# A change to a kernel

A Trainium2 kernel in raw Bass. Each change is traced through the code before it is run; then its result is given, and at the end why.

## The inputs

From the reference program:

~~~python
D_MODEL = 1024
BATCH = 1
SEQ = 512
DEPTH = 2
CHUNK = 64
Q_BLOCK = 128
D_MIX = D_MODEL
N_GROUPS = 4
GROUP_WIDTH = D_MIX // N_GROUPS
HEAD_DIM = 64
GROUP_HEADS = GROUP_WIDTH // HEAD_DIM
MLA_Q_LORA = D_MODEL // 4
MLA_KV_LORA = D_MODEL // 8
MLA_NOPE = HEAD_DIM
MLA_ROPE = HEAD_DIM // 2
MLA_V = HEAD_DIM
ROPE_BASE = 10000.0
DIFF_QK = HEAD_DIM // 2
IDX_HEADS = 8
IDX_DIM = 32
TOPK_MAX = 256
CONV_WIDTH = 3
NUM_BUCKETS = 32
MAX_DISTANCE = 128
N_BIAS_HEADS = 2 * GROUP_HEADS + GROUP_HEADS
NORM_EPS = 1e-6
NEG = -1e30
IN_COLS = sum(w for _, w in IN_SPLITS)
DEPTH_2 = 1
MIX_WIDTH = D_MODEL
N_HEADS = MIX_WIDTH // HEAD_DIM
N_HEADS_B = N_HEADS // 4
N_HEADS_A = N_HEADS - N_HEADS_B
WIDTH_A = N_HEADS_A * HEAD_DIM
WIDTH_B = N_HEADS_B * HEAD_DIM
DILATED_PATTERNS = ((128, 1), (512, 4), (2048, 16))
DIL_BLOCK = 128
MOBA_BLOCK = 256
MOBA_TOPK = 3
MOBA_QCHUNK = 64
N_MEM = 256
CROSS_HEADS = 4
CROSS_HEAD_DIM = D_MODEL // CROSS_HEADS
REL_BUCKETS = 32
def setup_inputs(seed=0):
    out = dict(first_inputs(seed))
    for name, value in second_inputs(seed + 1).items():
        if name != "x":
            out[name + "_2"] = value
    return out
def setup_inputs(seed=0):
    import zlib
    import numpy as np
    out = dict(_drawn_inputs(seed))
    spreads = {}
    factors = {'mla_qa_g': 8.0,
     'mla_kva_g': 7.48,
     'g_out_b_2': 3.321,
     'g_cross_2': 8.0,
     'g_mem_2': 8.0,
     'g_ffn2_2': 3.751}
    for name, (base, spread) in spreads.items():
        noise = np.random.default_rng([zlib.crc32(name.encode()), seed]).standard_normal(out[name].shape)
        drawn = base * np.exp(spread * noise) if base else spread * noise
        out[name] = __import__('jax').numpy.asarray(drawn.astype(out[name].dtype))
    for name, factor in factors.items():
        out[name] = (out[name] * factor).astype(out[name].dtype)
    return out
~~~

## The kernel

This version passes the check below. Parts that the changes do not touch are left out, as marked.

~~~python
from contextlib import ExitStack
import numpy as np
import concourse.bass as bass
from concourse import mybir
P = 128
S = 512
D = 1024
KC = D // P
NT = S // P
NQB = S // P
DEPTH = 2
CHUNK = 64
# ... lines 13 to 15 left out
MEM = 256
# ... lines 17 to 20 left out
RING = 4
SLOT = 8 * P
LAYER_SLOTS = 44
# ... lines 24 to 40 left out
STREAM = ("QI0", "QI1", "KI", "KR", "CQ0", "CQ1", "CKV", "BQ0", "BQ1", "BK0", "BK1", "SQ0", "SQ1", "SK0", "SK1",
          "VT0", "VT1", "VT2", "VT3", "GT0", "GT1", "GT2", "GT3", "UQ", "UK", "UV", "GT4", "GT5", "GT6", "GT7",
          "DB0", "DB1", "DC0", "DC1", "DH0", "DH1") + tuple(f"OUT{c}" for c in range(KC))
TAKE = ("QI0", "QI1", "KR", "KI", "CQ0", "CQ1", "CKV", "BQ0", "BK0", "VT0", "BQ1", "BK1", "VT1", "UK", "UV", "UQ",
        "GT0", "GT1", "GT2", "GT3", "DB0", "VT2", "DB1", "VT3", "SQ0", "SK0", "SQ1", "SK1", "DC0", "DC1",
        "GT4", "GT5", "DH0", "DH1", "GT6", "GT7") + tuple(f"OUT{c}" for c in range(KC))
FILLERS = ("BQ1", "VN0", "BK1", "VT1", "UK0", "UQ0", "UK1", "UQ1", "UV0", "UQ2", "UV1", "UQ3", "GT0", "VN1", "GT1", "GT2", "GT3",
           "DB0", "VT2", "DB1", "VN2", "VT3", "SQ0", "SK0", "VN3", "SQ1", "SK1", "SS0", "DC0", "SR0", "DC1", "SR1",
           "GT4", "GT5", "DH0", "DH1", "GT6", "GT7")
JOBS = ("QI0", "QI1", "KR", "CQ0", "CQ1", "CKV", "BQ0", "BK0", "VT0") + tuple(n for n in FILLERS if n[:2] not in ("VN", "UK", "UV")) \
    + tuple(f"OUT{c}" for c in range(KC))
JOB = {name: n for n, name in enumerate(JOBS)}
# ... lines 53 to 56 left out
SLOT_OF = {name: i for i, name in enumerate(TAKE)}
SLOT_JOB = [JOB[{"UQ": "UQ3", "UK": "UQ1", "UV": "UQ3", "KI": "KR"}.get(name, name)] for name in TAKE]
# ... lines 59 to 64 left out
MIX_WINDOWS = (
    ("Q1", "K1", "VT1"),
# ... lines 67 to 75 left out
GROUP_B = 2
MIX_GUESTS = {"Q1": {2: "VN0", 4: "MT0"}, "K1": {4: "MT1"}, "VT1": {4: "MT2"}, "Q2": {1: "VN1", 4: "MT3"},
# ... lines 78 to 85 left out
MIX_JOB = {name: FFN1_JOB + FFN_JOBS + n for n, name in enumerate(MIX_JOBS)}
# ... lines 87 to 124 left out
for _n in range(2, LAYER_SLOTS + 2):
    if is_split(_n):
        PREP.setdefault({RAW[-1] + 1: "UK1", RAW[-1] + 2: "UQ2"}.get(_n, JOBS[SLOT_JOB[half_before(_n)]]), []).append(_n)
# ... lines 128 to 133 left out
LATENT_AT = ((2, 5), (2, 7), (3, 1))
IDX_OF = [[4 * m + g for m, (job, k) in enumerate(IDX_AT) if job == i for g in range(4)] for i in range(len(IDX_JOBS))]
# ... lines 136 to 141 stand in the diff
def step_qb(s):
    return QB_ORDER[s // 2 % 4 if s < B_STEPS else s % 4]
# ... lines 144 to 154 left out
def fill_plan():
    pieces = []
    for name in FILLERS:
# ... lines 158 to 174 left out
END = {name: s for s, fills in enumerate(PLAN) for name, k in fills}
ENDED = [[name for name in FILLERS if END[name] == s] for s in range(FILL_STEPS)]
O_STEP = (10, 18, 22, 26, 32, 34)
# ... lines 178 to 192 left out
Y_HIGH = {0: C_STEP, 1: O_STEP[3] + 1, 2: END["SR0"] + 1, 3: END["SR1"] + 1, 4: O_STEP[4] + 1, 5: O_STEP[5],
          6: max(END["GT6"], END["DH0"]) + 3, 7: max(END["GT7"], END["DH1"]) + 3}
Y_ORDER = sorted(range(KC), key=lambda c: (Y_HIGH[c], c))
# ... lines 196 to 248 left out
def build(nc, x, wstream, params, gains, tab1, tab2, hot1, hot2, rope, ident_in, mem, lines1, lines2, out):
    ctx = ExitStack()
    with ctx:
# ... lines 252 to 259 left out
        def sem(name):
            return ctx.enter_context(nc.semaphore(name))
# ... lines 262 to 265 left out
        turned = [bank("turned0"), bank("turned1")]
# ... lines 267 to 269 left out
        whi = sb("whi", [P, 2, SLOT])
# ... lines 271 to 275 left out
        R = sb("R", [P, S])
        ident = sb("ident", [P, P])
        ones = sb("ones", [P, P])
        prob = sb("prob", [P, 4, S])
        sq = prob
        pT = sb("pT", [P, 4, S])
# ... lines 282 to 292 left out
        ms = sb("ms", [P, 16])
# ... lines 294 to 310 left out
        yhi = over("yhi", "arena", [P, KC, S], at[0])
# ... lines 312 to 332 left out
        wT = pT[0:8, 1, :]
        at[0] = 0
        xnat = view(NT, D)
# ... lines 336 to 359 left out
        wload = [sem(f"wload{s}") for s in range(RING)]
        hi_ready = sem("hi_ready")
        lo_ready, pool_lo_ready = sem("lo_ready"), sem("pool_lo_ready")
# ... lines 363 to 369 stand in the diff
        bias1_masked, zero2_set, gain2_ready = sem("bias1_masked"), sem("zero2_set"), sem("gain2_ready")
        job_done = sem("job_done")
# ... lines 372 to 378 left out
        hh_ready, h_ready = sem("hh_ready"), sem("h_ready")
        last_ready, gnext_ready = sem("last_ready"), sem("gnext_ready")
        idx_hi_ready, idx_lo_ready = sem("idx_hi_ready"), sem("idx_lo_ready")
        idx_done = sem("idx_done")
        kw_ready, kidx_out, kidx_moved = sem("kw_ready"), sem("kidx_out"), sem("kidx_moved")
        relu_ready, idx_added = sem("relu_ready"), sem("idx_added")
        topk_step = sem("topk_step")
        mask_ready, cbias_ready = sem("mask_ready"), sem("cbias_ready")
        bhi_ready, b_ready, chi_ready, c_ready = sem("bhi_ready"), sem("b_ready"), sem("chi_ready"), sem("c_ready")
        krope_moved, krope_step, kA_ready = sem("krope_moved"), sem("krope_step"), sem("kA_ready")
# ... lines 389 to 399 left out
        x_bank = (proj[0], proj[1], turned[0], turned[1], score[0], score[1], opsum[0], opsum[1])
# ... lines 401 to 420 left out
        B_PARTS = {"BQ0": (bqT, bq_hi, bq_lo), "BK0": (bkT, bk_hi, bk_lo), "BQ1": (bqT, bq_hi, bq_lo), "BK1": (bkT, bk_hi, bk_lo)}
        C_PARTS = {"SQ0": (cqT, cq_hi, cq_lo), "SK0": (ckT, ck_hi, ck_lo), "SQ1": (cqT, cq_hi, cq_lo), "SK1": (ckT, ck_hi, ck_lo)}
        B_NAMES, C_NAMES = list(B_PARTS), list(C_PARTS)
        UNITS = layer_units()
        cbias_users = [a for a, u in enumerate(UNITS) if u[0] == "C" and u[2]]
# ... lines 426 to 439 left out
        def wait_out(eng, L, *names):
            for b in range(2):
                last = max((JOB[name] for name in names if bank_of(L, name) == b), default=None)
                if last is not None:
                    eng.wait_ge(job_free[b], uses(L, JOBS[last]) + 1)
# ... lines 445 to 464 left out
        final_bank = [proj[FINAL_JOB % 2], proj[1 - FINAL_JOB % 2], score[0], score[1], opsum[0], opsum[1], turned[1],
                      proj[FINAL_JOB % 2]]
        def x_turned(eng, c):
            if c < 2:
                eng.wait_ge(job_done, XT_JOB + c + 1)
            else:
                eng.wait_ge(xt_done, c - 1)
        block = ctx.enter_context(nc.Block())
        @block.sync
        def _(sp):
            for n, (tab, hot, heads) in enumerate(((tab1, hot1, N_B1), (tab2, hot2, N_B2))):
                sp.dma_start(tabbuf[0:34, n, 0:heads], tab).then_inc(tab_loaded[n], 16)
# ... lines 477 to 490 stand in the diff
            def load(n, s):
                src = wstream[n] if isinstance(n, int) else wstream[bass.ds(n, 1)].rearrange("a p n -> p (a n)")
                sp.dma_start(ring[:, s, :], src).then_inc(wload[s], 16)
            for L in range(DEPTH):
                for i in range(LAYER_SLOTS):
                    sp.wait_ge(job_done, layer_job(L, JOBS[SLOT_JOB[i]]) + 1)
                    to = L * LAYER_SLOTS + i + RING
                    load(to - to % LAYER_SLOTS + TAKE_FROM[to % LAYER_SLOTS] if to < FFN1_AT else to, i % RING)
            def load_v(n):
                u, block = (stream_of(n) - PAIR_AT - 4 * KC) % 2, stream_of(n) // 2 * 2
                assert (PAIR_AT + 4 * KC) % 2 == 0
                src = bass.AP(wstream.tensor, block * P * SLOT + u * 4 * P, [[SLOT, P], [P * SLOT, 2], [1, 4 * P]])
                sp.dma_start(ring[:, n % RING, :].rearrange("p (b n) -> p b n", b=2), src).then_inc(wload[n % RING], 16)
            def load2(first, last):
                for n in range(first, last):
                    if n + RING < N_SLOTS:
                        slot_used(sp, n)
# ... lines 508 to 511 left out
            def load_ffn(n0, j0):
                with sp.Fori(0, FC // 2) as i:
                    for s in range(4):
                        sp.wait_ge(job_done, i * 4 + (j0 + s + 1))
                        load(i * 4 + (stream_of(n0) + s + RING), s)
                load2(n0 + 2 * FC, n0 + FFN_SLOTS)
            def load_bias2(heads):
                for h in heads:
                    sp.dma_start(bias2[:, h, :], bass.AP(lines2.tensor, h * FW, [[1, P], [1, S]])).then_inc(bias2_loaded, 16)
            load_bias2(range(B2_EARLY))
            load_ffn(FFN1_AT, FFN1_JOB)
            sp.wait_ge(job_done, FFN1_JOB + FFN_JOBS)
            load_bias2(range(B2_EARLY, N_B2))
            sp.dma_start(memnat, mem.rearrange("(t p) d -> p t d", p=P)).then_inc(mem_loaded, 16)
            load2(PAIR_AT, FFN2_AT)
            load_ffn(FFN2_AT, FFN2_JOB)
            for n in range(8):
                t, half = n // 2, n % 2
                sp.wait_ge(onat_ready[half], t + 1)
                sp.dma_start(out[t * P:(t + 1) * P, half * S:(half + 1) * S], onat[:, t, half * S:(half + 1) * S])\
                    .then_inc(out_saved, 16)
            sp.wait_ge(out_saved, 16 * 8)
        @block.gpsimd
        def _(pool):
            pool.memset(ones[:, :], 1.0).then_inc(ones_set, 1)
            pool.memset(halves[:, :], 0.0).then_inc(ones_set, 1)
            pool.memset(mhalf[:, :], -0.5).then_inc(ones_set, 1)
            pool.wait_ge(ones_set, 3)
            pool.memset(halves[0:HD, 0:1], 1.0).then_inc(ones_set, 1)
            pool.memset(halves[HD:P, 1:2], 1.0).then_inc(ones_set, 1)
            def root(n):
                pool.tensor_tensor(ms[:, 0:n], ms[:, 0:n], mhalf[:, 0:n], ALU.pow).then_inc(root_ready, 1)
            def make_low(s, h, count):
                pool.wait_ge(hi_ready, count)
# ... lines 546 to 549 left out
            def add_square(ready, count, c):
# ... lines 551 to 553 left out
                pool.tensor_tensor(sq[:, 3, :], sq[:, 0, :] if c == 1 else sq[:, 3, :], sq_last if c == KC - 1 else sq[:, c % 3, :],
                                   ALU.add).then_inc(sq_added, 1)
# ... lines 556 to 558 left out
            pool.wait_ge(ones_set, 5)
# ... lines 560 to 567 left out
            def layer(L):
# ... lines 569 to 591 left out
                for h in range(4):
                    pool.tensor_tensor(kA[rows, h, :], krope[rows, 0, :], krope[rows, 1, :], ALU.add).then_inc(kA_ready, 1)
                pool.wait_ge(kA_ready, L * 4 + 4)
                def q_rope(h, low):
# ... lines 596 to 600 left out
                    pool.tensor_tensor(qA[rows, h, :], qA[rows, h, :], swq[rows, h, :], ALU.add).then_inc(qA_ready, 1)
                    pool.wait_ge(qA_ready, L * 4 + (h + 1))
                def low_b(name):
                    src, hi, lo = B_PARTS[name]
                    n, pair = B_NAMES.index(name), int(name[2])
                    pool.wait_ge(bhi_ready, L * 4 + (n + 1))
                    pool.tensor_tensor(rounded(lo[:, pair, :]), src[:, pair, :], hi[:, pair, :], ALU.subtract).then_inc(b_ready, 1)
                    pool.wait_ge(b_ready, L * 4 + (n + 1))
                def low_c(name):
                    src, hi, lo = C_PARTS[name]
                    n, pair = C_NAMES.index(name), int(name[2])
                    pool.wait_ge(chi_ready, L * 4 + (n + 1))
                    pool.tensor_tensor(rounded(lo[:, pair, :]), src[:, pair, :], hi[:, pair, :], ALU.subtract).then_inc(c_ready, 1)
                def c_bias(a):
# ... lines 615 to 621 left out
                    pool.tensor_tensor(cbias[:, n % 4, 0:width(qb)], index[:, qb - 1, 0:width(qb)],
                                       rising(bias1[:, 8 + 2 * pair + h, :], width(qb)), ALU.add).then_inc(cbias_ready, 1)
# ... lines 624 to 638 left out
            def add_both(L):
                for c in range(1, KC):
# ... lines 641 to 646 left out
                    pool.tensor_tensor(sqg[0], sqg[0], sqg_of(c), ALU.add).then_inc(sqg_added, 1)
# ... lines 648 to 665 left out
            for s in range(MIX_FILLED):
                if s - 2 in O2_STEP and O2_STEP[s - 2] == GROUP_B - 1:
                    pool.wait_ge(o2sq_ready, GROUP_B)
                    pool.tensor_tensor(o2sqB[:, 0, :], o2sqB[:, 0, :], o2sqB[:, 1, :], ALU.add).then_inc(o2B_added, 1)
                if s - 2 in O2_STEP and O2_STEP[s - 2] > GROUP_B:
# ... lines 671 to 674 left out
                    pool.tensor_tensor(o2sq[:, 0, :], o2sq[:, 0, :], o2sq[:, 1, :], ALU.add).then_inc(o2sq_added, 1)
# ... lines 676 to 685 left out
            norm_root(SPREAD_NO[R_FFN2])
            add_squares(N_FINAL)
# ... lines 688 to 693 stand in the diff
                    j = BIAS_JOB + 2 * n + half
                    if j >= 2:
# ... lines 696 to 700 left out
            for tok in range(NT):
                pe.wait_ge(x_loaded[tok], 16)
                for c in range(KC):
                    if tok == 0 and c < 2:
                        pe.wait_ge(job_free[c], XT_JOB // 2)
                    mm = pe.transpose(x_bank[c][:, tok * P:(tok + 1) * P], xnat[:, tok, c * P:(c + 1) * P], ident[:, :])
                    if tok == NT - 1:
                        mm.then_inc(job_done if c < 2 else xt_done, 1)
            pe.wait_ge(ones_set, 5)
            def add_squares(to, col, chunk, first=False, blocks=NT, weights=None):
                w = ones[:, 0:1] if weights is None else weights
                n = w.shape[1]
                for t in range(blocks):
                    mm = pe.matmul(to[:, col + n * t:col + n * (t + 1)], chunk[:, t * P:(t + 1) * P], w,
                                   start=(first and t == 0), stop=False, skip_group_check=True)
                return mm
            def norm_sum(n):
                pe.wait_ge(sq_added, (n - 1) * (KC - 1) + (KC - 1))
                add_squares(turned[0], 0, sq[:, 3, :], True).then_inc(sum_done, 1)
            def spread_roots(to, factors, rows=P, row0=0, blocks=NT):
                for t in range(blocks):
                    mm = pe.matmul(to[row0:row0 + rows, t * P:(t + 1) * P], ones[:, 0:rows], factors[:, t, :],
                                   start=True, stop=True)
                return mm
            def norm_spread(r):
                pe.wait_ge(spread_ready, r + 1)
                spread_roots(turned[1], spread[0]).then_inc(spread_done, 1)
            def products(b, s, h, blocks, hi, lo, rhs, first=True, last=True, there=None):
                for n, k in enumerate(blocks):
# ... lines 730 to 732 left out
                    for p, (w, v) in enumerate(((whi[:, h, cols], hi), (whi[:, h, cols], lo), (wlo[:, s, cols], hi))):
                        mm = pe.matmul(b, rounded(w), rounded(rhs(v, k)), start=(first and n == 0 and p == 0),
                                       stop=(last and n == len(blocks) - 1 and p == 2))
                return mm
            def chunk_of(v, k):
                return v[:, k, :]
            def first_job(b):
                pe.wait_ge(job_free[0], XT_JOB // 2 + 1)
                for k in range(KC + LOW_LAG):
                    if k < KC:
                        cols = slice(k * P, (k + 1) * P)
                        pe.wait_ge(h_ready, k + 1)
                        for v in (hhi, hlo):
# ... lines 746 to 753 left out
            for L in range(DEPTH):
# ... lines 755 to 777 left out
                def raw_slot(name):
                    i = SLOT_OF[name]
                    pe.wait_ge(wload[i % RING], L * (16 * LAYER_SLOTS // RING) + 16 * (i // RING + 1))
                    return ring[:, i % RING, :]
                def turn_v(n):
# ... lines 783 to 786 left out
                        pe.wait_ge(o_free[n - 2], L * 3 + 1)
                    for t in range(NT):
                        mm = pe.transpose(V_BANK[n][:, t * P:(t + 1) * P], vstage[:, n % 2, t * P:(t + 1) * P], ident[:, :])
                    mm.then_inc(v_turned, 1)
                def turn_w(k):
                    if k == 4:
                        wait_out(pe, L, "KR")
                        for t in range(NT):
                            mm = pe.matmul(opsum[0][:, 8 * t:8 * (t + 1)], wT[:, t * P:(t + 1) * P], ident[0:8, 0:8],
                                           start=True, stop=True)
                        mm.then_inc(wi_turned, 1)
                def spread_there(k):
                    if k == SPREAD_CHUNK:
                        if L == 0:
                            pe.wait_ge(xt_out, 1)
# ... lines 802 to 807 left out
                if L == 0:
                    pe.wait_ge(xt_out, 2)
                    pe.wait_ge(xt_out2, 4)
                in_job("KR")
                in_job("CQ0", turn_w)
                def idx_quad(n):
# ... lines 814 to 818 left out
                    for p, (q, k) in enumerate(((idx_hi, idx_hi), (idx_hi, idx_lo), (idx_lo, idx_hi))):
# ... lines 820 to 826 left out
                for n, name in enumerate(IDX_JOBS):
                    for k in range(KC):
# ... lines 829 to 831 left out
                        if (n, k) in LATENT_AT:
                            c = LATENT_AT.index((n, k))
                            pe.wait_ge(latsq_ready, L * 3 + (c + 1))
                            mm = add_squares(turned[0], NT * (c // 2), sq[:, c, :], c == 0)
                            if c == 2:
                                mm.then_inc(latsum_done, 1)
                for k in range(KC):
                    in_chunk("VT0", k)
                    if k == 0:
                        pe.wait_ge(spread_ready, L * LAYER_ROOTS + (R_LATENT + 1))
                        spread_roots(turned[1], spread[0][:, 0:NT, :])
                        spread_roots(turned[0], spread[0][:, NT:2 * NT, :]).then_inc(spread_done, 1)
# ... lines 844 to 857 left out
                def up_v(half):
                    w, b = raw_slot("UV"), opsum[1]
                    pe.wait_ge(up_out, L * 4 + 2 + half)
                    for t in range(2):
                        tok = (2 * half + t) * P
# ... lines 863 to 974 left out
                def out_chunks(c, chunks, wait=False):
# ... lines 976 to 980 left out
                    mm = products(proj[bank_of(L, name)][:, :], i % RING, half_of(i), chunks, yhi, ylo, chunk_of,
                                  first=(chunks[0] == Y_ORDER[0]), last=(chunks[-1] == Y_ORDER[-1]),
                                  there=(lambda k: pe.wait_ge(y_ready, L * KC + (Y_ORDER.index(k) + 1))) if wait else None)
# ... lines 984 to 998 left out
            def h_there(norm):
                def there(k):
# ... lines 1001 to 1003 left out
                    if norm == N_FIRST and k == SUM_CHUNK:
                        pe.wait_ge(sq_added, (norm - 1) * (KC - 1) + (KC - 1))
                        add_squares(turned[0], 0, sq[:, 3, :]).then_inc(sum_done, 1)
                        pe.wait_ge(sqg_ready, DEPTH * (KC - 1) + 1)
                        add_squares(turned[0], NT, sqg_of(KC - 1)).then_inc(sumg_done, 1)
# ... lines 1009 to 1012 left out
            def spread_there(r):
                def there(k):
                    if k == (SPREAD_CHUNK if r != R_FIRST else SPREAD_CHUNK + 1):
                        norm_spread(r)
                        if r == R_FIRST:
                            spread_roots(turned[0], spread[0][:, NT:2 * NT, :]).then_inc(R1_ready, 1)
# ... lines 1019 to 1054 left out
            def kv_chunk(name, k):
# ... lines 1056 to 1068 left out
                else:
                    u, t = n % 2, k // 4
                    kk, tok = 4 * u + k % 4, slice(t * P, (t + 1) * P)
# ... lines 1072 to 1185 left out
            for k in range(KC):
# ... lines 1187 to 1193 left out
                if k == 5:
                    pe.wait_ge(o2sq_ready, KC)
                    add_squares(turned[0], 0, sq[:, 0, :]).then_inc(o2sum_done, 1)
# ... lines 1197 to 1200 left out
            spread_roots(turned[0], spread[0][:, NT:2 * NT, :]).then_inc(spread_done, 1)
# ... lines 1202 to 1261 left out
            for n in range(8):
# ... lines 1263 to 1265 left out
                if n == 1:
                    pe.wait_ge(sq_added, (N_FINAL - 1) * (KC - 1) + (KC - 2))
                    add_squares(turned[0], 0, sq[:, 3, :], True)
                    pe.wait_ge(sq_ready, (N_FINAL - 1) * KC + KC)
                    add_squares(turned[0], 0, sq_last).then_inc(sum_done, 1)
# ... lines 1271 to 1278 left out
        def _(act):
            for t in range(NT):
                act.dma_start(xnat[:, t, :], x[t * P:(t + 1) * P, :]).then_inc(x_loaded[t], 16)
                if t == 0:
                    act.dma_start(ident[:, :], ident_in).then_inc(ident_loaded, 16)
            act.dma_start(par[:, :], params[0]).then_inc(par_loaded, 16)
# ... lines 1285 to 1291 stand in the diff
                    j = BIAS_JOB + 2 * n + half
                    act.wait_ge(job_done, j + 1)
                    act.activation(linebuf[0:heads, n, half * (FW // 2):(half + 1) * (FW // 2)],
                                   proj[j % 2][0:heads, 0:FW // 2], ACT.Copy, scale=-1.0).then_inc(job_free[j % 2], 1)
                square_x(n)
# ... lines 1297 to 1300 left out
            def high(src, dst, ready, scale=1.0):
                act.activation(rounded(dst), src, ACT.Copy, scale=scale).then_inc(ready, 1)
            def make_high(s, h, half=None):
                if half is None:
                    high(ring[:, s, :], whi[:, h, :], hi_ready)
                elif half == 0:
                    act.activation(rounded(whi[:, h, 0:SLOT // 2]), ring[:, s, 0:SLOT // 2], ACT.Copy)
                else:
                    high(ring[:, s, SLOT // 2:SLOT], whi[:, h, SLOT // 2:SLOT], hi_ready)
            def make_high2(n, half=None):
                if half != 1:
                    act.wait_ge(wload[n % RING], 16 * (n // RING + 1))
                    slot_used(act, half_before(n))
                make_high(n % RING, half_of(n), half)
            def high_h(c, gain_ap):
                high(xT[:, c, :], hhi[:, c, :], hh_ready, gain_ap)
            def copy_R(spreads):
                act.wait_ge(spread_done, spreads)
                act.activation(R[:, :], turned[1][:, :], ACT.Copy).then_inc(R_ready, 1)
            def softmax_exp(n, i, W, total=None):
                act.wait_ge(min_ready, n)
                act.activation(prob[:, i, 0:W], prob[:, i, 0:W], ACT.Exp, bias=negmax[:, i:i + 1], scale=-1.0,
                               accum_out=rowsum[:, i:i + 1] if total is None else total).then_inc(exp_ready, 1)
            def copy_turned(g, W, turns, pvs):
                act.wait_ge(turn_done, turns)
# ... lines 1326 to 1337 stand in the diff
                if c >= 4:
                    act.wait_ge(sqg_added, L * (KC - 2) + (c - 3))
# ... lines 1340 to 1342 left out
            for L in range(DEPTH):
# ... lines 1344 to 1346 left out
                def prepare_after(name):
                    for i in PREP.get(name, ()):
                        act.wait_ge(wload[i % RING], L * (16 * LAYER_SLOTS // RING) + 16 * (i // RING + 1))
                        act.wait_ge(job_done, layer_job(L, JOBS[SLOT_JOB[half_before(i)]]) + 1)
                        if i == SLOT_OF["KR"]:
                            at = SLOT_OF["KI"]
                            act.wait_ge(wload[at], L * (16 * LAYER_SLOTS // RING) + 16)
# ... lines 1354 to 1357 left out
                        make_high(i % RING, half_of(i))
                act.wait_ge(wload[1], L * (16 * LAYER_SLOTS // RING) + 16)
                act.wait_ge(job_done, layer_job(L, "QI0"))
                make_high(1, 1)
                if L == 0:
                    act.wait_ge(h_ready, KC)
                    for c in range(4, KC):
                        act.activation(xT[:, c, :], x_bank[c][:, :], ACT.Copy).then_inc(xt_out2, 1)
                copy_R(L * 2 + 1)
                for n, name in enumerate(("QI0", "QI1")):
# ... lines 1368 to 1370 left out
                prepare_after("KR")
# ... lines 1372 to 1376 left out
                wait_out(act, L, "KR")
# ... lines 1378 to 1409 left out
                def copy_up_q(h):
                    name = f"UQ{h}"
                    src = take(name)
                    act.activation(qA[0:96, h, :], src[0:96, :], ACT.Copy, scale=-(96 ** -0.5))
                    act.activation(swq[HD:HD + 32, h, :], src[96:P, :], ACT.Copy, scale=-(96 ** -0.5)).then_inc(job_free[bank_of(L, name)], 1)
# ... lines 1415 to 1445 left out
                for s in range(LAST_STEP):
                    if 2 <= s < FILL_STEPS:
                        for g in step_groups(s - 2):
# ... lines 1449 to 1452 left out
                            act.activation(pT[:, g % 4, 0:W], turned[g % 2][:, 0:W], ACT.Copy).then_inc(turn_out, 1)
# ... lines 1454 to 1500 left out
            act.wait_ge(wload[1], 16 * (FFN1_AT // RING + 1))
# ... lines 1502 to 1504 left out
            def ffn(j0, n0, f, norm):
# ... lines 1506 to 1516 left out
                def prepare_up(i, s):
                    act.wait_ge(wload[(s + 2) % RING], i * 16 + 16 * ((n0 + s + 2) // RING + 1))
# ... lines 1519 to 1536 left out
            def kv_copy(n):
                j = MIX_JOB[f"KV{n}"]
                act.wait_ge(job_done, j + 1)
                if n < KC:
                    dst, src = ckT2[:, n, :], proj[j % 2][:, 0:MEM]
                else:
                    dst = cv2[:, :, (n - KC - 1) * P:(n - KC + 1) * P]
                    src = proj[j % 2][:, :].rearrange("p (t c) -> p t c", c=MEM)
                act.activation(dst, src, ACT.Copy).then_inc(job_free[j % 2], 1)
# ... lines 1546 to 1587 left out
            def square_heads(p):
# ... lines 1589 to 1591 left out
                to = o2sqB[:, p, :] if p < GROUP_B else sq[:, 0, :] if p == KC - 1 else o2sq[:, min(p - GROUP_B, 1), :]
                act.activation(to, yT[:, PAIR_ORDER[p], :], ACT.Square).then_inc(o2sq_ready, 1)
# ... lines 1594 to 1663 left out
            for t in range(NT):
                act.wait_ge(final_turned, 2 * t + 1)
                act.activation(onat[:, t, 0:S], final_bank[2 * t][:, :], ACT.Copy, scale=ms[:, t:t + 1]).then_inc(onat_ready[0], 1)
            act.wait_ge(par_loaded, 16 * (DEPTH + 1))
        @block.vector
        def _(dve):
            def make_low(s, h, count):
                dve.wait_ge(hi_ready, count)
# ... lines 1672 to 1678 left out
            def low_y(count, c, high=yhi2):
                dve.wait_ge(y_hi, count)
                dve.tensor_tensor(rounded(ylo[:, c, :]), yT[:, c, :], high[:, c, :], ALU.subtract).then_inc(y_ready, 1)
            def mean_squares(src, parts):
                for to, src_at, n, size in parts:
                    ins = dve.tensor_scalar(ms[:, to:to + n], src[:, src_at:src_at + n], 1.0 / size, EPS, ALU.mult, ALU.add)
                return ins
            def spread_diag(r, to, columns):
                dve.wait_ge(root_ready, r + 1)
                for i, c in enumerate(columns):
                    ins = dve.tensor_scalar(to[:, i, :], ident[:, :], ms[:, c:c + 1], None, ALU.mult)
                return ins
            def norm(n, r, second):
                second()
                dve.wait_ge(sum_done, n)
                mean_squares(turned[0], ((0, 0, NT, D),)).then_inc(mean_ready, 1)
# ... lines 1695 to 1699 left out
            def row_min(i, W, src, bias):
                dve.tensor_tensor_reduce(prob[:, i, 0:W], src[:, 0:W], bias, 1.0, 3e38, ALU.add, ALU.min,
                                         negmax[:, i:i + 1]).then_inc(min_ready, 1)
            def residual(j_done, j, c, scale):
                dve.wait_ge(job_done, j_done)
                dve.scalar_tensor_tensor(xT[:, c, :], proj[j % 2][:, :], scale, xT[:, c, :], ALU.mult, ALU.add)\
                    .then_inc(job_free[j % 2], 1)
            def scaled(dst, src, factors, scale=1.0):
                if scale == 1.0:
                    return dve.tensor_tensor(dst, src, factors, ALU.mult)
# ... lines 1710 to 1716 stand in the diff
                dve.scalar_tensor_tensor(rounded(hlo[:, c, :]), x_bank[c][:, :], par[:, P_NORM + c:P_NORM + c + 1], hhi[:, c, :],
                                         ALU.mult, ALU.subtract).then_inc(h_ready, 1)
# ... lines 1719 to 1723 left out
            copy_x(3).then_inc(xt_out, 1)
            spread_diag(R_NORM, spread[0], range(NT)).then_inc(spread_ready, 1)
            copy_x(2).then_inc(xt_out, 1)
# ... lines 1727 to 1729 left out
            for L in range(DEPTH):
# ... lines 1731 to 1737 left out
                def out_of(name, dst, scale=1.0):
                    scaled(dst, take(name)[:, :], R[:, :], scale).then_inc(job_free[bank_of(L, name)], 1)
                if L > 0:
                    norm(L, L * LAYER_ROOTS + R_NORM, lambda: make_low(1, 1, L * LAYER_SPLIT + 2))
                for i in range(2):
                    a = P_LAM + 64 * i
                    dve.tensor_tensor_reduce(lamtmp[:, 32 * i:32 * i + 32],
                                             par[:, a:a + 32], par[:, a + 32:a + 64], 1.0, 0.0,
                                             ALU.mult, ALU.add, lam[:, i:i + 1]).then_inc(lam_step, 1)
                dve.wait_ge(R_ready, L + 1)
                def low_idx(n):
                    src = qidxT[:, n, :] if n < 2 else kidxT
                    dve.wait_ge(idx_hi_ready, L * 3 + (n + 1))
                    dve.tensor_tensor(rounded(idx_lo[:, n, :]), src, idx_hi[:, n, :], ALU.subtract).then_inc(idx_lo_ready, 1)
                for n, name in enumerate(("QI0", "QI1")):
                    out_of(name, qidxT[:, n, :])
                    prepare_after(name)
                    if n:
                        low_idx(0)
                src = take("KR")
                scaled(kidxT[32:64, :], src[32:64, :], R[32:64, :]).then_inc(kidx_out, 1)
                low_idx(1)
                scaled(wT, src[0:8, :], R[0:8, :], 1.0 / 16)
                scaled(krope[HD:HD + 32, 0, :], src[HD:HD + 32, :], R[HD:HD + 32, :])
                scaled(krope[HD + 32:P, 1, :], src[HD + 32:P, :], R[HD + 32:P, :]).then_inc(job_free[bank_of(L, "KR")], 1)
                low_idx(2)
                b_scale = -(32 ** -0.5)
                steps = 3 * (1 + TOPK_HALVES)
                def topk_half(n):
                    dve.wait_ge(topk_step, L * steps + (3 * n + 3))
# ... lines 1768 to 1777 left out
                for i, name in enumerate(IDX_JOBS):
                    for n in IDX_OF[i]:
# ... lines 1780 to 1785 left out
                        else:
                            dve.wait_ge(idx_added, L * IDX_UNITS + (n - 2))
                            dve.scalar_tensor_tensor(index[:, qb - 1, 0:W], relu[:, n % 4, 0:W], w, index[:, qb - 1, 0:W],
                                                     ALU.mult, ALU.add).then_inc(idx_added, 1)
                    if not IDX_OF[i]:
# ... lines 1791 to 1795 left out
                        mean_squares(turned[0], ((0, 0, NT, 256), (NT, NT, NT, 128))).then_inc(mean_ready, 1)
# ... lines 1797 to 1809 left out
                for n, name in enumerate(B_NAMES[:2]):
                    src, hi, lo = B_PARTS[name]
                    dve.wait_ge(bhi_ready, L * 4 + (n + 1))
                    dve.tensor_tensor(rounded(lo[:, 0, :]), src[:, 0, :], hi[:, 0, :], ALU.subtract).then_inc(b_ready, 1)
# ... lines 1814 to 1839 left out
                def row_scales(s):
# ... lines 1841 to 1843 left out
                    if s < B_STEPS:
# ... lines 1845 to 1849 left out
                        dve.scalar_tensor_tensor(prob[:, i, 0:W], prob[:, i + 1, 0:W], r, prob[:, i, 0:W],
                                                 ALU.mult, ALU.add).then_inc(scaled_ready, 2)
# ... lines 1852 to 1876 left out
                def conv(i, part):
# ... lines 1878 to 1883 left out
                    if part == 1:
                        dve.wait_ge(conv_step, s0 + 1)
                        dve.tensor_scalar(dC[:, i, :], dU[:, i, :], w[2], None, ALU.mult).then_inc(conv_step, 1)
                        for late in (1, 2):
                            dve.wait_ge(conv_step, s0 + (1 + late))
                            dve.scalar_tensor_tensor(dC[:, i, late:S], dU[:, i, 0:S - late], w[2 - late], dC[:, i, late:S],
                                                     ALU.mult, ALU.add).then_inc(conv_step, 1)
                        dve.wait_ge(conv_step, s0 + 4)
                        dve.tensor_tensor(dC[:, i, :], dC[:, i, :], dB[:, i, :], ALU.mult).then_inc(conv_step, 1)
                def subln_mean():
                    dve.scalar_tensor_tensor(beps, bsum, EPS, bsum, ALU.mult, ALU.mult).then_inc(beps_ready, 1)
                    src = take("SS0")
                    dve.wait_ge(beps_ready, L + 1)
                    dve.scalar_tensor_tensor(ms[:, :], src[:, 0:4 * NT], 1.0 / HD, beps, ALU.mult, ALU.add)\
# ... lines 1898 to 1922 left out
                for s in range(LAST_STEP + 1):
                    if 1 <= s <= STEPS:
                        row_scales(s - 1)
                    if s < STEPS:
                        row_mins(s)
                    for name in EARLY[s] if s < FILL_STEPS else ():
                        evict(name)
                    if s < MASK_STEP:
                        for n in TOPK_AT[s]:
                            topk_half(n)
                    if s == MASK_STEP:
                        mask()
# ... lines 1935 to 1940 left out
                        if name[:2] == "DH":
                            conv(int(name[2]), 1)
                    for name in ENDED[s] if s < FILL_STEPS else ():
                        if name not in EARLY[s]:
                            evict(name)
                    for n, c in enumerate(Y_ORDER):
                        if Y_HIGH[c] + 1 == s:
                            low_y(L * KC + (n + 1), c, yhi)
                def next_gain():
                    dve.wait_ge(par_loaded, L * 16 + 32)
                    dve.tensor_scalar(last[:, :], par[:, P_LCOMP:P_LCOMP + 1], 0.0, None, ALU.is_equal).then_inc(last_ready, 1)
                    dve.wait_ge(last_ready, L + 1)
                    dve.scalar_tensor_tensor(gnext[:, :], gain2[:, :], last[:, :], par[:, P_NORM:P_NORM + KC], ALU.mult, ALU.add)\
                        .then_inc(gnext_ready, 1)
                if L == 0:
                    dve.wait_ge(gain2_ready, 1)
                    dve.wait_ge(xt_out2, 4)
# ... lines 1958 to 1967 left out
            def ffn(j0, n0, f, next_norm):
                s0 = split_no(n0)
                def up_jobs(i, first=False):
                    for s in range(2):
# ... lines 1972 to 1974 left out
                        scaled(tmp[:, s, :], proj[j % 2][:, :], R[:, :]).then_inc(job_free[j % 2], 1)
# ... lines 1976 to 1982 left out
                        dve.scalar_tensor_tensor(tmp[:, s, :], tanh[:, s, :], 1.0, tmp[:, s, :], ALU.add, ALU.mult)\
# ... lines 1984 to 1989 left out
                        dve.tensor_tensor(tmp[:, s, :], tmp[:, s, :], R[:, :], ALU.mult).then_inc(inner_done, 1)
# ... lines 1991 to 2018 left out
            dve.tensor_scalar(ms[:, NT:2 * NT], turned[0][:, NT:2 * NT], 1.0 / D, None, ALU.mult).then_inc(meang_step, 1)
# ... lines 2020 to 2107 left out
            mean_squares(turned[0], ((0, 0, NT, 768), (NT, NT, NT, 256))).then_inc(heads_step, 1)
            dve.wait_ge(heads_step, 1)
            dve.reciprocal(ms[:, 2 * NT:3 * NT], ms[:, 0:NT]).then_inc(heads_step, 1)
            dve.wait_ge(heads_step, 2)
            dve.tensor_tensor(ms[:, NT:2 * NT], ms[:, NT:2 * NT], ms[:, 2 * NT:3 * NT], ALU.mult).then_inc(mean_ready, 1)
# ... lines 2113 to 2121 left out
            def residual_heads(c):
                j = MIX_JOB[f"OUT{c}"]
                dve.wait_ge(job_done, j + 1)
                dve.tensor_tensor(tmp[:, c % 2, :], proj[j % 2][:, :], R[:, :], ALU.mult).then_inc(out_step, 1)
                dve.wait_ge(out_step, c + 1)
                dve.tensor_tensor(xT[:, c, :], xT[:, c, :], tmp[:, c % 2, :], ALU.add).then_inc(job_free[j % 2], 1)
# ... lines 2128 to 2143 left out
            def after_cq(c):
                j = MIX_JOB[f"CQ{c}"]
                dve.wait_ge(job_done, j + 1)
                scaled(cqT2[:, c, :], proj[j % 2][:, :], R[:, :], -1.0 / 16).then_inc(job_free[j % 2], 1)
# ... lines 2148 to 2186 left out
            mean_squares(turned[0], ((0, 0, NT, D),)).then_inc(mean_ready, 1)
# ... lines 2188 to 2292 left out
~~~

## The check

Each version is built for the chip and then run in the instruction-level simulator with its race detector on. The run must end, and the outputs must be finite and agree with the reference within bounds. A version can fail by a data race, a semaphore race, a deadlock, NaN or inf, wrong values, a read of memory that it has not written, or a refusal by the build. The simulator fills memory that was never written with NaN and refuses most reads of bytes that still belong to an earlier tile.

## Change 1, to the kernel above

~~~diff
--- before.py
+++ after.py
@@ -136,6 +136,7 @@
 LAYER_SM, LAYER_GR, LAYER_PAIRS = 64, 48, 6
 SUM_CHUNK, SPREAD_CHUNK = 5, 3
 LOW_LAG = 4
+WARM = 9
 STEPS, B_STEPS, C_STEP = 32, 16, 24
 FILL_STEPS = STEPS + 2
 QB_ORDER = (0, 3, 1, 2)
@@ -363,7 +364,7 @@
         part_done = sem("part_done")
         x_loaded = [sem(f"x_loaded{t}") for t in range(NT)]
         ident_loaded, gain_loaded, par_loaded = sem("ident_loaded"), sem("gain_loaded"), sem("par_loaded")
-        xsq_ready, xt_done, xt_out, xt_out2 = sem("xsq_ready"), sem("xt_done"), sem("xt_out"), sem("xt_out2")
+        xsq_ready, xsq2_ready, xt_done, xt_out, xt_out2 = sem("xsq_ready"), sem("xsq2_ready"), sem("xt_done"), sem("xt_out"), sem("xt_out2")
         tab_loaded = [sem("tab1_loaded"), sem("tab2_loaded")]
         ones_set, line_saved = sem("ones_set"), sem("line_saved")
         bias1_loaded, bias2_loaded, mem_loaded = sem("bias1_loaded"), sem("bias2_loaded"), sem("mem_loaded")
@@ -477,14 +478,16 @@
                 sp.dma_start(hotbuf[0:32, n, :], hot[0:32, :]).then_inc(tab_loaded[n], 16)
                 sp.dma_start(hotbuf[32:34, n, :], hot[32:34, :]).then_inc(tab_loaded[n], 16)
             for s in range(RING):
-                sp.wait_ge(x_loaded[min(s + 1, NT - 1)], 16)
+                if s:
+                    sp.wait_ge(x_loaded[min(s + 1, NT - 1)], 16)
                 sp.dma_start(ring[:, s, :], wstream[TAKE_FROM[s]]).then_inc(wload[s], 16)
             for n, (heads, lines) in enumerate(((N_B1, lines1), (N_B2, lines2))):
                 wait_out2(sp, BIAS_JOB + 2 * n, BIAS_JOB + 2 * n + 1)
                 sp.dma_start(lines, linebuf[0:heads, n, :]).then_inc(line_saved, 16)
             sp.wait_ge(line_saved, 32)
             sp.wait_ge(xt_done, KC - 2)
-            sp.wait_ge(xsq_ready, NT)
+            sp.wait_ge(xsq_ready, 2)
+            sp.wait_ge(xsq2_ready, 2)
             for h in range(N_B1):
                 sp.dma_start(bias1[:, h, :], bass.AP(lines1.tensor, h * FW, [[1, P], [1, S]])).then_inc(bias1_loaded, 16)
             sp.dma_start(ropes[HD:HD + 32, :, :], rope).then_inc(bias1_loaded, 16)
@@ -688,6 +691,9 @@
             norm_root(len(SPREAD_NO) + 2 * DEPTH)
         @block.tensor
         def _(pe):
+            pe.wait_ge(ones_set, 1)
+            for _ in range(WARM):
+                pe.matmul(turned[0][:, 0:P], ones[:, :], ones[:, :], start=True, stop=True)
             for n, heads in enumerate((N_B1, N_B2)):
                 pe.wait_ge(tab_loaded[n], 48)
                 for half in range(2):
@@ -1285,7 +1291,7 @@
             act.dma_start(gain[:, :], gains).then_inc(gain_loaded, 16)
             def square_x(tok):
                 act.wait_ge(x_loaded[tok], 16)
-                to = (prob, pT)[tok // 2][:, tok % 2 * 2:tok % 2 * 2 + 2, :].rearrange("p a b -> p (a b)")
+                to = prob[:, 2 * tok:2 * tok + 2, :].rearrange("p a b -> p (a b)")
                 act.activation(to, xnat[:, tok, :], ACT.Square, accum_out=ms[:, tok:tok + 1]).then_inc(xsq_ready, 1)
             for n, heads in enumerate((N_B1, N_B2)):
                 for half in range(2):
@@ -1326,12 +1332,11 @@
                 if pvs is not None:
                     act.wait_ge(pv_done, pvs)
                 act.activation(pT[:, g % 4, 0:W], turned[g % 2][:, 0:W], ACT.Copy).then_inc(turn_out, 1)
-            square_x(2)
-            square_x(3)
-            act.wait_ge(wload[0], 16)
-            make_high(0, 0)
             act.wait_ge(par_loaded, 16)
             for c in range(KC):
+                if c == 1:
+                    act.wait_ge(wload[0], 16)
+                    make_high(0, 0)
                 x_turned(act, c)
                 high(x_bank[c][:, :], hhi[:, c, :], hh_ready, par[:, P_NORM + c:P_NORM + c + 1])
             def square_first(L, c):
@@ -1710,7 +1715,12 @@
                 return dve.scalar_tensor_tensor(dst, src, scale, factors, ALU.mult, ALU.mult)
             def copy_x(c):
                 return dve.tensor_copy(xT[:, c, :], x_bank[c][:, :])
-            dve.wait_ge(xsq_ready, NT)
+            for tok in range(2, NT):
+                dve.wait_ge(x_loaded[tok], 16)
+                dve.tensor_tensor_reduce(pT[:, 2 * tok - 4:2 * tok - 2, :].rearrange("p a b -> p (a b)"), xnat[:, tok, :], xnat[:, tok, :],
+                                         1.0, 0.0, ALU.mult, ALU.add, ms[:, tok:tok + 1]).then_inc(xsq2_ready, 1)
+            dve.wait_ge(xsq_ready, 2)
+            dve.wait_ge(xsq2_ready, 2)
             dve.tensor_scalar(ms[:, 0:NT], ms[:, 0:NT], 1.0 / D, EPS, ALU.mult, ALU.add).then_inc(mean_ready, 1)
             for c in range(KC):
                 dve.wait_ge(hh_ready, c + 1)
~~~

### Trace

1. The hunks in order.
- `WARM = 9`: a new trip count.
- New semaphore `xsq2_ready`; `xsq_ready` stays.
- SP: `ring[:, 0, :]` is loaded without the wait on `x_loaded[1]`. Before the `bias1` loads, `xsq_ready >= 4` becomes `xsq_ready >= 2` plus `xsq2_ready >= 2`.
- PE: a wait `ones_set >= 1`, then nine 128x128 matmuls of `ones` into `turned[0][:, 0:128]`.
- ACT `square_x`: the destination is now always in `prob`.
- ACT: `square_x(2)` and `square_x(3)` go; `wload[0]` and `make_high(0, 0)` move behind the first `high`.
- DVE: two `tensor_tensor_reduce` over `xnat` for tokens 2 and 3, scratch in `pT`, sums in `ms[:, 2:4]`, then waits for 2 and 2.

2. Semaphore addition. One name is added and obtained through the same `sem(name)`. The total of semaphores cannot be formed because many declarations are left out. One more against the limit of 256 stated in the Trainium skill (Trainium Architecture) is small growth.

3. SP ring loads. With s=0 the DMA to `ring[:, 0, :]` is issued at once; s=1 waits `x_loaded[2]`, s=2 and s=3 wait `x_loaded[3]`. Did the dropped wait protect memory? `x_loaded[1]` is the completion of a write into `xnat[:, 1, :]`. It says nothing about a reader of the ring, so it protects no earlier ring access. The first reader is `make_high(0, 0)`, still behind `act.wait_ge(wload[0], 16)`, which is the full count of that one DMA. The next load of slot 0 is in the L loop behind `job_done`. Closed.

4. The `bias1` gate. If `bias1` or `ropes` shares bytes with `xnat` or the squares, all readers of `xnat` must be done. Readers are the PE transposes, ACT for tokens 0 and 1, and DVE for tokens 2 and 3. `sp.wait_ge(xt_done, KC - 2)` needs 6, raised by the last-token transposes of c=2..7; c=0 and 1 are issued earlier on PE, where matmuls complete in program order. `xsq_ready` reaches 2 from `square_x(0)` and `square_x(1)`. `xsq2_ready` reaches 2 only after both DVE reductions. Every reader is covered.

5. Can a wait become unreachable? `square_x(n)` is called in the loop over `(N_B1, N_B2)`, so n=0,1 and `xsq_ready` ends at 2. Both printed waiters, SP and DVE, now ask for 2. No printed wait still asks for `NT`. `xsq2_ready` ends at 2 and both waiters ask for 2.

6. PE warm matmuls: who wrote `ones`? The first Pool instruction is `pool.memset(ones[:, :], 1.0).then_inc(ones_set, 1)`, covering all 128x128. The next two memsets raise the same semaphore with no wait between. Can their increments meet `>= 1` before `ones` is complete? The Trainium skill (TensorE) gives GpSimd as strict FIFO per Q7, and its GPSIMD page says an instruction completes when all eight cores are done. Each core finishes its share of the first memset before starting the second, so the second cannot complete on all eight before the first. Value 1 means `ones` is written. The wait holds.

7. Warm matmul operands. Stationary `ones[:, :]` is [128,128] and moving `ones[:, :]` is [128,128]; the output has 128 columns at a bank start, 512 bytes of fp32, inside one bank. Both operands start at partition 0. The existing `spread_roots` already uses `ones[:, 0:rows]` as a stationary operand against fp32 factors. Each matmul has `start=True, stop=True`, so the group closes itself and no sum is left open.

8. Does the value 128 left in `turned[0]` leak? `x_bank[2]` is `turned[0]`. The transposes for c=2 write columns 0:128, 128:256, 256:384, 384:512 over tok=0..3. Tok 0 covers exactly the warmed columns. They are PE writes issued after PE writes, landing in issue order. The bias jobs between use `proj`, as the ACT reads of `proj[j % 2]` show. Would a transpose add onto set `has_written` bits? For c=0 and 1 the same transposes already land in `proj` banks that bias matmuls wrote beforehand, and tok=1..3 land in banks whose other columns were written; the same `pe.transpose` call yields an overwrite there in the passing version. Those `proj` columns held nonzero bias lines, so an add would have shown. The first foreign reader of `turned[0]` waits `x_turned`, i.e. `xt_done >= 1`, raised by the last transpose of c=2. No bank conflict arises, as no other engine has a printed access to `turned[0]` before that.

9. `square_x` destination. Old: tok 0 gives `prob[:, 0:2]`, tok 1 gives `prob[:, 2:4]`. New: `2*0:2` and `2:4`. Identical; only tokens 0 and 1 call it.

10. ACT reordering. New order: `par_loaded`, `x_turned(0)`, `high` c=0, `wload[0]`, `make_high(0, 0)`, `x_turned(1)`, `high` c=1, up to c=7. `hi_ready` still gets its first increment from slot 0 and half 0, so count 1 means the same data. `hh_ready` is incremented c=0..7 in order. ACT in this stretch needs only PE transposes and DMAs. PE transposes need `x_loaded` and the `job_free` increments that ACT gave in the bias loop. DVE waiting `hh_ready >= 2` depends on `wload[0]`, an SP DMA with no compute wait before it. No cycle.

11. DVE reductions. Tok=2: out `pT[:, 0:2, :]` flattened to [128,1024]; tok=3: `pT[:, 2:4, :]`. Inputs `xnat[:, tok, :]` are [128,1024], both in SBUF at the same start partition, so the different-quadrant hang does not apply. The argument form `1.0, 0.0, ALU.mult, ALU.add, accum` is that of the `lamtmp` instruction: sum of x*x from 0. This equals ACT's Square sum up to rounding. Each read is behind `dve.wait_ge(x_loaded[tok], 16)`, the completion of that token's own load.

12. `ms`. ACT writes columns 0 and 1, DVE 2 and 3: different bytes. The following `tensor_scalar` on `ms[:, 0:4]` reads DVE's own results; a same-engine read after write needs a semaphore. `dve.wait_ge(xsq2_ready, 2)` stands in front, and `xsq_ready >= 2` covers ACT. Pool's `root` belongs behind `mean_ready`, unchanged.

13. `pT` changed writer, from ACT after all bias jobs to DVE as soon as x tokens arrive. Does an earlier user of those bytes exist? `pT = sb("pT", ...)` is its own allocation; the printed view is `wT = pT[0:8, 1, :]`, written by DVE much later. ACT's `pT` copies come in the attention steps, behind products of DVE's results. Whether `tabbuf`, `hotbuf` or `linebuf` lies over `pT` is in left-out lines and nothing printed says so.

14. ACT no longer reads `xnat` tokens 2 and 3, so later arena writes by ACT must be ordered after DVE's reads. ACT's next printed writes are `hhi` and `whi`; the `xT` copies follow `act.wait_ge(h_ready, KC)`, which DVE raises after its reductions in its in-order stream. Pool's root result also follows `mean_ready`. These orders carry the DVE reads with them.

15. Weighing. No printed line yields a fault. The riskiest new access is the DVE write of `pT` and read of `xnat`, closed by `x_loaded[tok]` in front and by `sp.wait_ge(xsq2_ready, 2)` before `bias1`; the early read of `ones` is closed by Pool's FIFO completion. The residue is an unseen overlay on `pT`. The forecast is that the version passes.

Verdict before the run: it passes the check (chance of passing: 87 in 100).

### Result

The version failed with a data race.

~~~text
RaceCondition: Single-core race (core 0)
READ(whi) without proper synchronization with prior op WRITE(whi) which is Activation instruction #15, but this READ is only synchronized with Activation instructions through #14.
Prior Instruction I-8873 : ACT Activation wait:S[wload0]>=16 out=[dt.float32r@whi_set:[[2048, 128], [1, 1024]]] in=[dt.float32@ring_set:[[4096, 128], [1, 1024]], 0, 1, 0] func=ActivationFunctionType.Copy  update:S[hi_ready]++1
Current Instruction I-1220 :  PE Matmult wait:S[h_ready]>=1 out=[dt.float32@proj0_set:[[512, 128], [1, 512]]] in=[dt.float32r@hhi_set:[[4096, 128], [1, 512]], dt.float32r@whi_set:[[2048, 128], [1, 128]]] start_tensor_calc=True stop_tensor_calc=False tile_size=(128, 128) tile_position=(0, 0) 
~~~

## Trying a fix

The message names a PE matmul, I-1220, reading 128 columns of whi behind only h_ready>=1, and its prior write I-8873, Activation instruction #15: make_high(0, 0), the write after wload0>=16 that raises hi_ready. PE is synchronized with ACT only through #14. In first_job the wait is h_ready>=k+1. DVE raises h_ready to 1 after hh_ready>=1, the high of c=0. Before the change make_high(0, 0) preceded that high, so the chain carried the whi write. The new `if c == 1:` puts the write behind it; step 10 checked counts and cycles but missed this implied order. PE must wait for the whi write itself. A wait on hi_ready>=1 in first_job supplies it and keeps the new ACT order. Printed make_low readers already wait on hi_ready.

~~~diff
--- before.py
+++ after.py
@@ -744,4 +744,5 @@
                 return v[:, k, :]
             def first_job(b):
+                pe.wait_ge(hi_ready, 1)
                 pe.wait_ge(job_free[0], XT_JOB // 2 + 1)
                 for k in range(KC + LOW_LAG):
~~~

The first hi_ready increment comes from the ACT write that the message names, so every whi read in first_job now follows it. Later increments come from ACT in program order. No cycle appears: that write needs wload[0], par_loaded and the c=0 transposes, which PE issues before first_job. No semaphore or space is added. What remains is a second hidden race, likely around DVE's earlier writes of pT or its xnat reads, through left-out overlays. Chance of passing: 86 in 100.

The patched version passed the check.

The pass confirms the cause and shows no second fault behind it; the patched version was not run on a chip. The patch cures the race. It gives up no overlap that was legal, since the matmuls behind the new wait begin by reading `whi`, and the moved ACT order stays. The forecast's remaining risk, overlays on `pT` or `xnat`, was a guess at left-out lines, and the run reported no such race.

## Why change 1 failed

The rule comes from the message and the code: a cross-engine read needs a wait that covers the writer. Before the change the lines were protected indirectly: a completed c=0 `high` implied the earlier `make_high(0, 0)`, since the Trainium skill (TensorE) gives ScalarE as strict FIFO.

A chip is exposed too: PE can read `whi` before ACT fills it, especially when `wload[0]` is late. A product formed from the old bytes would be wrong; this was not run on a chip.

The trace in hindsight. Step 10 went wrong. It wrote "`hi_ready` still gets its first increment from slot 0 and half 0, so count 1 means the same data", then tested only for a cycle. That covers a reader of `whi` that waits on `hi_ready`. The PE reader was never visited: `first_job` opens with `pe.wait_ge(job_free[0], XT_JOB // 2 + 1)`, and in its loop `pe.wait_ge(h_ready, k + 1)` stands directly before `for v in (hhi, hlo):`. Tracing `h_ready >= 1` back through `hh_ready >= 1` to ACT would have ended one instruction before `make_high(0, 0)`. The increment that the `job_free[0]` wait counts last is in left-out lines; the message shows that it orders PE behind ACT no further than #14.

Step 15 inherits the error in "No printed line yields a fault" and looks for residue in an unseen overlay, while the patched version passes with every access to `pT` unchanged.

To carry over. When a producer is moved later on one engine's queue, list every reader of its output and trace each reader's waits back to a specific instruction on that queue. A reader may have been covered only by a later instruction's semaphore, which the move now puts in front.
